# A change to a kernel

A Trainium2 kernel in Tile. Each change is traced through the code before it is run; then its result is given, and at the end why.

## The inputs

From the reference program:

~~~python
D_MODEL = 1024
BATCH = 1
SEQ = 256
DEPTH = 2
HEAD_DIM = 64
N_SB_HEADS = 12
SB_WIDTH = N_SB_HEADS * HEAD_DIM
N_MEM_HEADS = 4
MEM_WIDTH = N_MEM_HEADS * HEAD_DIM
MEM_TOKENS = 256
MIX_WIDTH = SB_WIDTH + MEM_WIDTH
POOL_WINDOWS = (2, 4, 8, 16)
N_POOL_GROUPS = len(POOL_WINDOWS)
POOL_WIDTH = SB_WIDTH
POOL_GROUP = POOL_WIDTH // N_POOL_GROUPS
D_FF = -(-8 * D_MODEL // (3 * 256)) * 256
SB_BLOCK = 128
N_A_LAYERS = DEPTH // 2
N_B_LAYERS = DEPTH - N_A_LAYERS
EPS = 1e-6
DEPTH_2 = 1
PLE_DIM = 256
RMS_EPS = 1e-6
A_HEAD_DIM = 64
A_HEADS = D_MODEL // 128
A_WIDTH = A_HEADS * A_HEAD_DIM
MOBA_BLOCK = 256
MOBA_TOPK = 3
Q_CHUNK = 16
REL_BUCKETS = 32
REL_MAX_EXACT = REL_BUCKETS // 2
REL_MAX_DIST = 128
B_HEAD_DIM = 64
B_HEADS = D_MODEL // 128
B_WIDTH = B_HEADS * B_HEAD_DIM
DECAY_RANK = 64
ICLR_RANK = 64
GN_EPS = 64e-5
A_COLS = 4 * A_WIDTH
RW_COLS = 4 * B_WIDTH + DECAY_RANK + ICLR_RANK
IN_COLS = A_COLS + RW_COLS + 2 * D_MODEL
_drawn_inputs = setup_inputs
def setup_inputs(seed=0):
    out = dict(first_inputs(seed))
    for name, value in second_inputs(seed + 1).items():
        if name != "x":
            out[name + "_2"] = value
    return out
def setup_inputs(seed=0):
    import zlib
    import numpy as np
    out = dict(_drawn_inputs(seed))
    spreads = {}
    factors = {'mem_norm': 8.0,
     'b_norm_mix': 6.059,
     'k_k_2': 13.474,
     'ln_x_b_2': 4.283,
     'kv_norm': 3.185,
     'b_norm_ffn': 4.811}
    for name, (base, spread) in spreads.items():
        noise = np.random.default_rng([zlib.crc32(name.encode()), seed]).standard_normal(out[name].shape)
        drawn = base * np.exp(spread * noise) if base else spread * noise
        out[name] = __import__('jax').numpy.asarray(drawn.astype(out[name].dtype))
    for name, factor in factors.items():
        out[name] = (out[name] * factor).astype(out[name].dtype)
    return out
~~~

## The kernel

This version passes the check below. Parts that the changes do not touch are left out, as marked.

~~~python
import math
from contextlib import ExitStack
from itertools import zip_longest
import numpy as np
import concourse.bass as bass
import concourse.tile as tile
from concourse import mybir
from concourse._compat import with_exitstack
F32 = mybir.dt.float32
F32R = mybir.dt.float32r
BF16 = mybir.dt.bfloat16
I32 = mybir.dt.int32
AF = mybir.ActivationFunctionType
ALU = mybir.AluOpType
AX = mybir.AxisListType.X
PSUM = bass.MemoryType.PSUM
DRAM = bass.MemoryType.DRAM
P = 128
T = 256
NT = 2
D = 1024
HD = 64
FF = 2816
SBW = 768
EPS = 1e-6
GN_EPS = 64e-5
WINDOWS = (2, 4, 8, 16)
TOEP = 384
GR = 2
LAG = 2
RAW, PARTS = 4, 4
SIDE = 2
# ... lines 33 to 67 left out
    off, at = {}, 0
# ... lines 69 to 73 left out
def tile_kernel(ctx: ExitStack, tc: tile.TileContext, I, const, off, out):
    nc = tc.nc
    V, S, G, PE, SP = nc.vector, nc.scalar, nc.gpsimd, nc.tensor, nc.sync
    cp = ctx.enter_context(tc.tile_pool(name="cp", bufs=1))
    wp = ctx.enter_context(tc.tile_pool(name="wp", bufs=1))
    sm = ctx.enter_context(tc.tile_pool(name="small", bufs=6))
    pacc = ctx.enter_context(tc.tile_pool(name="pacc", bufs=2, space=PSUM))
    ptr = ctx.enter_context(tc.tile_pool(name="ptr", bufs=2, space=PSUM))
    dr = ctx.enter_context(tc.tile_pool(name="dr", bufs=1, space=DRAM))
    def cload(pool, key, rows=P, r0=0):
        o, n = off[key]
        t = pool.tile([P, n], F32, name="c_" + key)
        SP.dma_start(t[r0:r0 + rows], const[r0:r0 + rows, o:o + n])
        return t
    x = [cp.tile([P, D], F32, name=f"x{t}") for t in range(NT)]
    for a in (0, 512):
        SP.dma_start(x[0][:, a:a + 512], I["x"][0, 0:P, a:a + 512])
    warm = sm.tile([P, D], BF16, name="junk", bufs=1)[:, :512]
    V.memset(warm, 0.0)
    cold = ptr.tile([P, 512], F32, name="tr")
    for _ in range(8):
        PE.matmul(cold, warm[:, :P], warm, start=True, stop=True)
    one = cp.tile([P, 1], F32, name="one")
    G.memset(one, 1.0)
    S.activation(sm.tile([P, 2], F32, name="ss")[:, 0:1], one, AF.Square)
    ident = cp.tile([P, P], F32, name="ident")
    G.affine_select(ident, one.to_broadcast([P, P]), pattern=[[1, P]], base=0, channel_multiplier=-1,
                    compare_op=ALU.is_equal, fill=0.0)
    gcol = cp.tile([P, 80], F32, name="gcol")
    gcol_at = {}
    def load_gains(names, at):
        grow = wp.tile([P, 512 * GR], F32, name="raw", bufs=RAW)[:72, :P]
        r = 0
        for name, n in names:
            src = I[name] if len(I[name].shape) == 1 else I[name][0]
            S.dma_start(grow[r:r + n], src.rearrange("(k p) -> k p", p=P))
            gcol_at[name] = at + r
            r += n
        ps = ptr.tile([P, 512], F32, name="tr")
        PE.transpose(ps[:, :r], grow[:r], ident[:r, :r])
        V.tensor_copy(gcol[:, at:at + r], ps[:, :r])
    load_gains([("a_norm_mix", 8)], 0)
    def other_gains():
        load_gains([("mem_norm", 8), ("a_norm_ffn", 8), ("kv_norm", 8), ("b_norm_mix", 8), ("b_norm_ffn", 8),
                    ("g_pre_2", 8), ("a_scale", 6), ("final_norm", 8)], 8)
        gcol_at["both"] = 72
        V.tensor_mul(gcol[:, 72:80], gcol[:, gcol_at["final_norm"]:gcol_at["final_norm"] + 8],
                     gcol[:, gcol_at["g_pre_2"]:gcol_at["g_pre_2"] + 8])
    def aux(k):
        return pacc.tile([P, 512], F32, name=f"aux{k}", bufs=2)
    def gains(name, c):
        a = gcol_at[name] + c
        return gcol[:, a:a + 1]
    def newton(y, v, h, n, V=V):
        w = sm.tile([P, 8], F32, name="rs_w")[:, :n]
        V.tensor_scalar(y.bitcast(I32), v.bitcast(I32), -0.5, 1597463007.0, op0=ALU.mult, op1=ALU.add)
        for _ in range(3):
            if n == 1:
                V.tensor_scalar(w, y, y, h, op0=ALU.mult, op1=ALU.mult)
                V.tensor_scalar(y, w, 1.5, y, op0=ALU.add, op1=ALU.mult)
            else:
                V.tensor_mul(w, y, y)
                V.tensor_mul(w, w, h)
                V.scalar_tensor_tensor(y, w, 1.5, y, op0=ALU.add, op1=ALU.mult)
        return y
    def rsqrt(v, n):
        h = sm.tile([P, 8], F32, name="rs_h")[:, :n]
        V.tensor_scalar(h, v, -0.5, None, op0=ALU.mult)
        return newton(sm.tile([P, 8], F32, name="rs_y")[:, :n], v, h, n)
    def rstd_from(y, ss, V=V):
        v = sm.tile([P, 2], F32, name="ms")
        V.tensor_scalar(v[:, 0:1], ss, 1.0 / D, EPS, op0=ALU.mult, op1=ALU.add)
        V.tensor_scalar(v[:, 1:2], ss, -0.5 / D, -0.5 * EPS, op0=ALU.mult, op1=ALU.add)
        return newton(y, v[:, 0:1], v[:, 1:2], 1, V)
    def rstd_of(src, name=None, V=V, after=None):
        ss = sm.tile([P, 2], F32, name="ss")
        junk = sm.tile([P, D], BF16, name="junk", bufs=1)
        sq = S.activation(junk, src, AF.Square, accum_out=ss[:, 0:1])
        if after is not None:
            behind(sq, after)
        y = sm.tile([P, 1], F32, name="rs_y1") if name is None else cp.tile([P, 1], F32, name=name)
        return rstd_from(y, ss[:, 0:1], V)
# ... lines 156 to 158 left out
    more = {"pool": None, "n": 0}
    def load_granule(srcs, nk, n, gain=None, k0=0):
        raw = wp.tile([P, 512 * GR], F32, name="raw", bufs=RAW)
# ... lines 162 to 165 left out
        hi = pool.tile([P, 512 * GR], F32R, name="whi", bufs=PARTS)
        lo = pool.tile([P, 512 * GR], F32R, name="wlo", bufs=PARTS)
        rv = raw[:, :nk * n].rearrange("p (k n) -> p k n", k=nk)
        at = 0
# ... lines 170 to 188 left out
    def granule(key, srcs, nk, n, gain=None, k0=0):
        if key in granules:
            return granules.pop(key)
        granules[key] = load_granule(srcs, nk, n, gain, k0)
        return granules[key]
    def mm3(acc, act, k, w, kk, first, last):
        ah, al = act
        wh, wl = w
        PE.matmul(acc, ah[:, k], wh[:, kk], start=first, stop=False)
        PE.matmul(acc, ah[:, k], wl[:, kk], start=False, stop=False)
        PE.matmul(acc, al[:, k], wh[:, kk], start=False, stop=last)
    def block(name, wsrc, kc, ranges, act, gain=None, then=None, upto=8):
        n = sum(b - a for a, b in ranges)
        acc = pacc.tile([P, 512], F32, name="acc", bufs=2)
# ... lines 203 to 212 left out
    def parts(pool, tag, kc, bufs):
        return (pool.tile([P, kc, P], F32R, name=tag + "h", bufs=bufs),
                pool.tile([P, kc, P], F32R, name=tag + "l", bufs=bufs))
    def split(dst, c0, n, src, scale=None):
        h, l = dst
        hv = h[:, c0:c0 + n].rearrange("p a b -> p (a b)")
        lv = l[:, c0:c0 + n].rearrange("p a b -> p (a b)")
        if scale is None:
            S.activation(hv, src, AF.Copy)
            V.tensor_sub(lv, src, hv.bitcast(F32))
        else:
            S.activation(hv, src, AF.Copy, scale=scale)
            V.scalar_tensor_tensor(lv, src, scale, hv.bitcast(F32), op0=ALU.mult, op1=ALU.subtract)
    def transposed(src, n, ps=None):
        if ps is None:
            ps = ptr.tile([P, 512], F32, name="tr")
        for c in range(n):
            PE.transpose(ps[:, c * P:(c + 1) * P], src[:, c * P:(c + 1) * P], ident)
        return ps[:, :n * P]
    def prep(src, dst, scale=None):
        for q in range(2):
            split(dst, 4 * q, 4, transposed(src[:, 512 * q:512 * q + 512], 4), scale)
    NOSYNC = mybir.DependencyInfo(mybir.DependencyClass.NoSync, mybir.DependencyReason.DATA)
    def log_exp_tables(after):
        ld = S.add_instruction(mybir.InstLoadActFuncSet(name=nc.get_next_instruction_name(), ins=[], outs=[],
                                                        act_func_set_id=6))
        tc.add_manual_dep(ld.ins, after.ins.name, NOSYNC, reason="tables")
        return ld
    def behind(ins, ld):
        tc.add_manual_dep(ins.ins, ld.ins.name, NOSYNC, reason="tables")
    left, right = [], []
    def open_pool(name, side="left"):
        st = ExitStack()
        p = st.enter_context(tc.tile_pool(name=name, bufs=1, side=side))
        (left if side == "left" else right).append((name, st))
        return p
    def close_pool(name):
        s_ = left if left and left[-1][0] == name else right
        assert s_[-1][0] == name, (name, s_)
        s_.pop()[1].close()
    pools = {}
    def pool_of(name, side="left"):
        if name not in pools:
            pools[name] = open_pool(name, side)
        return pools[name]
    def last_out(t, name):
        if t == NT - 1:
            close_pool(name)
            flags.add("closed " + name)
    b1 = pool_of("b1")
    ff = pool_of("ff", "right")
    def act1():
        return parts(b1, "actT", 8, 5)
    KT, MV = {}, {}
    def mem_start():
        la = pools["la"]
        mm = [la.tile([P, D], F32, name="mem", bufs=2) for _ in range(2)]
        for m in range(2):
            SP.dma_start(mm[m], I["mem"][0, m * P:(m + 1) * P, :])
        acts = [act1() for _ in range(2)]
        for m in range(2):
            prep(mm[m], acts[m])
        shared["mem"] = acts, [rstd_of(mm[m]) for m in range(2)]
    def mem_kv(layer):
        acts, rst = shared["mem"]
        KT[layer] = b1.tile([P, 2, T], F32, name=f"KT{layer}")
        MV[layer] = [b1.tile([P, 256], F32, name=f"MV{layer}{m}") for m in range(2)]
# ... lines 280 to 288 left out
        for m in range(2):
            kt = b1.tile([P, 256], F32, name="memk", bufs=2)
# ... lines 291 to 293 left out
    def mem_attention(layer, q, cat):
        qT = b1.tile([P, 2, P], F32, name="mqT")
        S.activation(qT.rearrange("p a b -> p (a b)"), transposed(q, 2), AF.Copy, scale=HD ** -0.5)
        pm = b1.tile([P, 4, T], F32, name="mP")
        nm = sm.tile([P, 4], F32, name="mnm")
        den = sm.tile([P, 4], F32, name="mden")
        scs = [aux(j) for j in range(2)]
        for pr in range(2):
# ... lines 302 to 311 left out
        rd = sm.tile([P, 4], F32, name="mrd")
        V.reciprocal(rd, den)
        pT = b1.tile([P, 2, 4, P], F32, name="mPT")
        for m in range(2):
            ps = ptr.tile([P, 512], F32, name="tr")
# ... lines 317 to 325 left out
        o = b1.tile([P, 4, HD], F32, name="mo")
# ... lines 327 to 329 left out
    def add_to_x(t, cb, acc):
        V.tensor_add(x[t][:, cb:cb + 512], acc, x[t][:, cb:cb + 512])
    def project_out(t, layer, cat, gain=None):
        for cb in range(0, D, 512):
            acc = yield from block(layer + "wo", I[layer + "_w_out"][0], 8, [(cb, cb + 512)], cat, gain, upto=6)
            add_to_x(t, cb, acc)
    def ffn(t, layer):
# ... lines 337 to 340 left out
        c = sm.tile([P, 2], F32, name="ffc", bufs=4)
        V.tensor_scalar(c[:, 0:1], r, 0.5, None, op0=ALU.mult)
        V.tensor_mul(c[:, 1:2], c[:, 0:1], r)
        NB = FF // 256
        down = None
        hT = {}
        def turn(j, th):
            hT[j] = parts(ff, "hT", 2, 4)
            split(hT[j], 0, 2, transposed(th, 2))
        for j in range(NB + 1):
            if j < NB:
                acc = yield from block(layer + "gu", wgu, 8, [(256 * j, 256 * j + 256), (FF + 256 * j, FF + 256 * j + 256)],
                                       act, layer + "_norm_ffn")
                th = ff.tile([P, 256], F32, name="th", bufs=3)
# ... lines 355 to 373 left out
    def layer_a(t):
# ... lines 375 to 380 left out
        def then():
            rst.append(rstd_of(x[t], None, G, None if t else shared["hi"]))
            if t:
                other_gains()
        proj[t] = la.tile([P, D], F32, name=f"proj{t}")
# ... lines 386 to 389 left out
        if t == 0:
            shared["pool"] = [cload(la, "pool0"), cload(la, "pool1")]
            shared["poolx"] = cload(la, "poolx", 32, 96)
            wg = la.tile([P, 8, 192], F32, name="wg")
# ... lines 394 to 408 left out
        pT = la.tile([P, 6, P], F32, name="poolT", bufs=2)
        for half in range(2):
            ps = ptr.tile([P, 512], F32, name="tr")
# ... lines 412 to 422 left out
        for half in range(2):
            ps = ptr.tile([P, 512], F32, name="tr")
# ... lines 425 to 438 left out
    def layer_b(t):
        lb = pool_of("lb")
        if t == 0:
            tri_f = cload(lb, "sbtri")
            shared["tri"] = lb.tile([P, 2, P], F32R, name="tri")
            V.tensor_copy(shared["tri"], tri_f.rearrange("p (a b) -> p a b", a=2))
            shared["id_r"] = lb.tile([P, P], F32R, name="id_r")
# ... lines 446 to 449 left out
            shared["later"] = lb.tile([P, P], F32R, name="later")
# ... lines 451 to 455 left out
        kT[t] = lb.tile([P, 6, P], F32, name=f"kT{t}")
        vs[t] = lb.tile([P, SBW], F32, name=f"vs{t}")
        qT[t] = lb.tile([P, 6, P], F32, name=f"qT{t}")
        qm = lb.tile([P, 256], F32, name=f"qm{t}")
        def to_T(dst, c0, n, acc, scale=None):
            tmp = lb.tile([P, 512], F32, name="tmp", bufs=2)
            S.activation(tmp[:, :n * P], acc, AF.Copy, scale=rst)
            ps = transposed(tmp, n)
            dv = dst[:, c0:c0 + n].rearrange("p a b -> p (a b)")
            if scale is None:
                V.tensor_copy(dv, ps)
            else:
                V.tensor_scalar(dv, ps, scale, None, op0=ALU.mult)
        def stick(p0, n, cat):
            W = n * P
            wt, ld = {}, []
            for o in (0, 64):
                c = o // 64
                zs, sp = {}, {}
                for j in range(t, -1, -1):
# ... lines 476 to 484 left out
                    e = lb.tile([P, 512], F32, name=f"sbe{c}", bufs=2)[:, :W]
# ... lines 486 to 491 left out
                    sh = lb.tile([P, 512], F32R, name=f"sph{c}", bufs=2)[:, :W]
                    sl = lb.tile([P, 512], F32R, name=f"spl{c}", bufs=2)[:, :W]
# ... lines 494 to 496 left out
                for j in range(t, -1, -1):
# ... lines 498 to 502 left out
                    w = lb.tile([P, 512], F32, name=f"sbe{c}", bufs=2).rearrange("p (a b) -> p a b", a=4)
# ... lines 504 to 535 left out
    def bcast(pool, src, n, name, bufs=1, queue=SP):
        t = pool.tile([P, n], F32, name=name, bufs=bufs)
        queue.dma_start(t, bass.AP(tensor=src.tensor, offset=src.offset, ap=[[0, P], [1, n]]))
        return t
    PITCH = 8 * TOEP
    sk = dr.tile([P, 8, TOEP], F32, name="skew")
    def distance_biases(bb):
        hot = cload(bb, "hot", 32)
        neg = cload(bb, "neg")
        rb = bb.tile([32, 16, 8], F32, name="rb")
        SP.dma_start(rb[:, 0], I["rel_bias_2"])
        G.tensor_copy(rb[:, 1:], rb[:, 0:1].to_broadcast([32, 15, 8]))
        ps = ptr.tile([P, 512], F32, name="tr")
        PE.matmul(ps[:, :TOEP], rb.rearrange("p c h -> p (c h)"), hot[:32], start=True, stop=True)
        frow = bb.tile([P, TOEP], F32, name="frow")
        V.tensor_add(frow, ps[:, :TOEP], neg)
        skv = sk.rearrange("(n c) h x -> (c h) n x", c=16)
        SP.dma_start(skv, frow[:, None, :].to_broadcast([P, 8, TOEP]))
    w_in = I["w_in_2"][0]
    E = {}
    def silu2(dst, src, wk, name):
        th = wk.tile([P, 512], F32, name=name)
        S.activation(th, src, AF.Tanh, scale=0.5)
        V.scalar_tensor_tensor(dst, th, 1.0, src, op0=ALU.add, op1=ALU.mult)
    act2, rsth = {}, {}
    bq, bva, sza, vz, rk_, by, yr = {}, {}, {}, {}, {}, {}, {}
    def second(t):
# ... lines 563 to 567 left out
        def spread(src, n):
            return bcast(el, src, n, "bc", 3)
# ... lines 570 to 574 left out
        ss = sm.tile([P, 2], F32, name="ss")
        junk = sm.tile([P, D], BF16, name="junk", bufs=1)
        S.activation(junk, x[t], AF.Square, accum_out=ss[:, 0:1])
        for n, f in enumerate(shared["fn"]):
            V.tensor_mul(x[t][:, 512 * n:512 * n + 512], x[t][:, 512 * n:512 * n + 512], f)
        junk = sm.tile([P, D], BF16, name="junk", bufs=1)
        S.activation(junk, x[t], AF.Square, accum_out=ss[:, 1:2])
        v = sm.tile([P, 8], F32, name="msf")
# ... lines 583 to 586 left out
        rst = newton(cp.tile([P, 1], F32, name=f"rst2{t}"), v[:, 2:3], v[:, 3:4], 1, G)
        G.tensor_scalar(v[:, 4:5], v[:, 0:1], -0.5, None, op0=ALU.mult)
        rf = newton(cp.tile([P, 1], F32, name=f"rstf{t}"), v[:, 0:1], v[:, 4:5], 1, G)
        rsth[t] = cp.tile([P, 1], F32, name=f"rsth{t}")
        G.tensor_scalar(rsth[t], rst, 0.5, None, op0=ALU.mult)
        shared["rf", t] = rf
        act = act2[t]
        vz[t] = r2.tile([P, D], F32, name=f"vz{t}")
        by[t] = ys_.tile([P, 512], F32, name=f"by{t}")
        yr[t] = ys_.tile([P, 4, 2, HD], F32, name=f"yr{t}")
        rk_[t] = rp.tile([P, 1152], F32, name=f"rk{t}")
        def shifted(a, b, dsts):
# ... lines 599 to 603 left out
            col = el.tile([P, 512], F32, name="prev", bufs=3)
            S.activation(col[:, :n], acc, AF.Copy, scale=rst)
            cm = el.tile([P, 512], F32, name="col", bufs=4)
# ... lines 607 to 632 left out
        if t == 0:
            shared["bkT"] = mo.tile([P, 4, T], F32, name="bkT")
        def bT(dst, acc, scale):
            tmp = mo.tile([P, 512], F32, name="btmp")
            S.activation(tmp, acc, AF.Copy, scale=rst)
            V.tensor_scalar(dst, transposed(tmp, 4).rearrange("p (a b) -> p a b", a=4), scale, None, op0=ALU.mult)
        bq[t] = mo.tile([P, 4, P], F32, name=f"bqT{t}")
# ... lines 640 to 643 left out
        bva[t] = mo.tile([P, 512], F32, name=f"bva{t}")
        S.activation(bva[t], acc, AF.Copy, scale=rst)
        acc = yield from block("win", w_in, 8, [(1536, 2048)], act, "both")
        sza[t] = mo.tile([P, 512], F32, name=f"sza{t}")
        S.activation(sza[t], acc, AF.Copy, scale=rst)
        silu2(sza[t], sza[t], mo, "btmp")
        moba(t, mo)
        gates = {nm: gp.tile([P, D], F32, name=f"{nm}{t}") for nm in ("ga", "gb")}
        def gate(n, cb):
            c0 = 4224 + n * D + cb
            acc = yield from block("win", w_in, 8, [(c0, c0 + 512)], act, "both")
            S.activation(gates[("ga", "gb")[n]][:, cb:cb + 512], acc, AF.Tanh, scale=rsth[t])
# ... lines 656 to 658 left out
        yA = [mo.tile([P, 4, P], F32R, name=f"{n}{t}") for n in ("bqT", "sza")]
        split(yA, 0, 4, transposed(by[t], 4), 0.5)
        yB = []
        def split_yB():
            if f"out{t}" in flags and not yB:
                yB.extend(ys_.tile([P, 4, P], F32R, name=f"{n}{t}") for n in ("by", "yr"))
                split(yB, 0, 4, transposed(yr[t].rearrange("p a b c -> p (a b c)"), 4), 0.5)
# ... lines 666 to 687 left out
        pin = b3.tile([P, 256], F32, name="pin", bufs=2)
        SP.dma_start(pin, I["p_2"][0, 0, t * P:(t + 1) * P, :])
        pa = parts(b3, "pT", 2, 2)
        split(pa, 0, 2, transposed(pin, 2))
        behind(V.tensor_scalar(x[t], x[t], shared["rf", t], None, op0=ALU.mult), last)
        ys = b3.tile([P, D], F32, name="yo", bufs=2)
        ss = sm.tile([P, 2], F32, name="ss")
        junk = sm.tile([P, D], BF16, name="junk", bufs=1)
# ... lines 696 to 700 left out
        r = rstd_from(sm.tile([P, 1], F32, name="rs_y1"), ss[:, 0:1])
# ... lines 702 to 704 left out
        e_t = b3.tile([P, D], F32, name=f"e{t}")
# ... lines 706 to 711 left out
        for cb in range(0, D, 512):
            acc = yield from block("pg", I["w_ple_gate_2"][0], 8, [(cb, cb + 512)], hT)
            th = b3.tile([P, 512], F32, name="gth", bufs=2)
# ... lines 715 to 722 left out
    def rwkv():
# ... lines 724 to 727 left out
        for nm, wn, bn in (("wup", "w_up_2", "w0_2"), ("aup", "a_up_2", "a0_2")):
            c[nm] = el.tile([65, 512], F32, name=nm)
            SP.dma_start(c[nm][:64], I[wn][0])
            SP.dma_start(c[nm][64:65], I[bn])
        c["cinc"] = cload(el, "cinc")
        c["half"] = cload(el, "half")
        for t in range(NT):
            yield from rwkv_elem(t, el, eo, c)
        close_pool("elem")
        close_pool("rk")
        co = pool_of("core")
        ST = co.tile([P, 4, HD], F32, name="ST")
        shared["mask"] = co.tile([P, 2, P], F32, name="mask")
        for w, op in enumerate((ALU.is_gt, ALU.is_ge)):
            G.affine_select(shared["mask"][:, w], one.to_broadcast([P, P]), pattern=[[1, P]], base=0,
                            channel_multiplier=-1, compare_op=op, fill=0.0)
        for t in range(NT):
            rwkv_base(t, co)
            yield
        rwkv_blocks(co)
        for t in range(NT):
            for tok in zip_longest(*[rwkv_factors(t, g, co) for g in range(2)]):
                if "turn" not in tok:
                    yield
        for t in range(NT):
            yield from rwkv_inverse(t, co)
        for t in range(NT):
            if t:
                scale_state(co, ST)
            for _ in zip_longest(*[rwkv_core(t, g, co, ST) for g in range(2)]):
                yield
            yield from rwkv_out(t, co)
            flags.add(f"out{t}")
        close_pool("core")
        close_pool("eo")
        flags.add("core")
    def moba(t, mo):
# ... lines 765 to 767 left out
        den = sm.tile([P, 8], F32, name="bden")
        mx = sm.tile([P, 8], F32, name="bmx")
        for g in range(2):
            bias = mo.tile([P, 4, T], F32, name="bias")
            G.dma_start(bias, bass.AP(tensor=sk.tensor, offset=sk.offset + 127 + g * TOEP,
                                       ap=[[PITCH - 1, P], [2 * TOEP, 4], [1, T]]))
            pm = bias[:, :, s0:]
            for h in range(4):
                hh = 2 * h + g
                o = 64 * g
                if h % 2 == 0:
                    sc = ptr.tile([P, 512], F32, name="tr")
                sv = sc[:, (h % 2) * 256:(h % 2) * 256 + ns]
                PE.matmul(sv, bq[t][o:o + 64, h], kT_[o:o + 64, h, :ns], start=True, stop=True)
                V.tensor_tensor_reduce(pm[:, h], sv, pm[:, h], 1.0, -3e38, ALU.add, ALU.max, mx[:, hh:hh + 1])
            V.tensor_scalar(mx[:, g:8:2], mx[:, g:8:2], -1.0, None, op0=ALU.mult)
            for h in range(4):
                hh = 2 * h + g
                S.activation(pm[:, h], pm[:, h], AF.Exp, bias=mx[:, hh:hh + 1], accum_out=den[:, hh:hh + 1])
            pT = mo.tile([P, 2, 4, P], F32, name="bPT")
            for j in range(t + 1):
                ps = ptr.tile([P, 512], F32, name="tr")
                for h in range(4):
                    PE.transpose(ps[:, h * P:(h + 1) * P], pm[:, h, j * P:(j + 1) * P], ident)
                (S.copy if j else V.tensor_copy)(pT[:, j], ps.rearrange("p (a b) -> p a b", a=4))
            po = ptr.tile([P, 512], F32, name="tr")
            for h in range(4):
                hh = 2 * h + g
                for j in range(t + 1):
                    PE.matmul(po[:, h * HD:h * HD + HD], pT[:, j, h], va[j][:, hh * HD:hh * HD + HD],
                              start=(j == 0), stop=(j == t))
            rd = sm.tile([P, 4], F32, name="brd")
            V.reciprocal(rd, den[:, g:8:2])
            V.tensor_mul(by[t].rearrange("p (h two d) -> p h two d", h=4, two=2)[:, :, g],
                         po[:, :256].rearrange("p (h d) -> p h d", h=4), rd[:, :, None].to_broadcast([P, 4, HD]))
        V.tensor_mul(by[t], by[t], sza[t])
    def h3(ap):
        return ap.rearrange("p (h d) -> p h d", h=8)
    def b8(ap):
        return ap[:, :, None].to_broadcast([P, 8, HD])
    def rwkv_elem(t, el, eo, c):
        def late(c, nm, src):
            c[nm] = bcast(el, src, 512, "bc", 3, S)
        R, K = rk_[t][:, :512], rk_[t][:, 512:1024]
        d = {}
        def tl(name):
            tag = {"lw": "col", "aa": "col", "E2": "col", "E3": "col", "E1": "prev", "kk": "prev"}.get(name, name)
            return el.tile([P, 512], F32, name=tag, bufs={"col": 4, "prev": 3}.get(tag, 1))
        wadT = el.tile([65, 2, P], F32, name="wadT")
        ps = aux(t)
# ... lines 818 to 822 left out
        kk = tl("kk")
        V.tensor_mul(kk, K, c["kkc"])
        sq = tl("sq")
# ... lines 826 to 830 left out
        S.activation(lw, pw, AF.Tanh, scale=0.5)
        cc = -0.5 * math.exp(-0.5)
        V.tensor_scalar(lw, lw, cc, cc, op0=ALU.mult, op1=ALU.add)
        pa = aux(t)
# ... lines 835 to 837 left out
        S.activation(a, pa, AF.Tanh, scale=0.5)
        V.tensor_scalar(a, a, 0.5, 0.5, op0=ALU.mult, op1=ALU.add)
# ... lines 840 to 844 left out
        S.activation(E3, pl, AF.Exp, scale=-1.0)
# ... lines 846 to 851 left out
        d["mid"] = eo.tile([P, 16], F32, name=f"mid{t}")
        V.tensor_copy(d["mid"], pm[:, :16])
        yield
        n2 = sm.tile([P, 8], F32, name="n2")
        V.reduce_sum(n2, h3(sq), axis=AX)
# ... lines 857 to 864 left out
        V.scalar_tensor_tensor(k2, k2, 1.0, K, op0=ALU.add, op1=ALU.mult)
        own = eo if t == 0 else el
        yield
        d["bt"] = own.tile([P, 512], F32, name="bt")
        d["kt"] = own.tile([P, 512], F32, name="kt")
        V.tensor_mul(d["bt"], kk, a)
        V.tensor_mul(d["bt"], d["bt"], E3)
        V.tensor_mul(d["kt"], k2, E3)
# ... lines 873 to 877 left out
        d["bon"] = pools["ys"].tile([P, 8], F32, name=f"bon{t}")
# ... lines 879 to 883 left out
        d["AR"] = eo.tile([P, 4, 2, P], F32, name=f"AR{t}")
        d["bT"] = eo.tile([P, 4, P], F32, name=f"wbT{t}")
        d["kT"] = eo.tile([P, 4, P], F32, name=f"wkT{t}")
# ... lines 887 to 891 left out
        S.activation(th, z, AF.Tanh, scale=0.5)
        d["yb"] = pools["ys"].tile([P, 512], F32, name=f"yb{t}")
# ... lines 894 to 899 left out
        E[t] = d
    lsk = [dr.tile([8, P, 32], F32, name=f"lsk{t}") for t in range(NT)]
    xsk = [dr.tile([8, P, 32], F32, name=f"xsk{t}") for t in range(NT)]
    def of_blocks(sk_):
        return sk_.rearrange("h (b r) c -> (h b) r c", r=32)
    def of_rows(sk_):
        return sk_.rearrange("h r c -> r h c")
    def rwkv_base(t, co):
        AR, bTt, d = E[t]["AR"], E[t]["bT"], E[t]
        pLs = [aux(g) for g in range(2)]
        for h in range(4):
            for g in range(2):
                o = 64 * g
                PE.matmul(pLs[g][:, h * P:(h + 1) * P], AR[o:o + 64, h, 0], bTt[o:o + 64, h], start=True, stop=True)
        Ld = co.tile([P, 8, 32], F32, name=f"Ld{t}")
        d["Lc"] = co.tile([P, 8, 32], F32, name=f"Lc{t}")
        for g in range(2):
            pv = pLs[g].rearrange("p (a b) -> p a b", a=4)
            for r in range(0, P, 32):
                S.copy(Ld[r:r + 32, 4 * g:4 * g + 4], pv[r:r + 32, :, r:r + 32])
            for r in (32, 96):
                V.tensor_copy(d["Lc"][r:r + 32, 4 * g:4 * g + 4], pv[r:r + 32, :, r - 32:r])
        G.dma_start(of_rows(lsk[t]), Ld)
    def rwkv_blocks(co):
        Lb = co.tile([64, 32, 32], F32, name="KM11")
        tb = co.tile([64, 256], F32, name="rhs0")
        for t in range(NT):
            G.dma_start(Lb[32 * t:32 * t + 32], of_blocks(lsk[t]))
        G.affine_select(Lb, Lb, pattern=[[1, 32], [-1, 32]], base=0, channel_multiplier=0, compare_op=ALU.is_gt, fill=0.0)
        for j in range(1, 31):
            n = 31 - j
            tv = tb[:, :n * j].rearrange("p (a b) -> p a b", a=n)
            G.tensor_mul(tv, Lb[:, j + 1:, j:j + 1].to_broadcast([64, n, j]), Lb[:, j:j + 1, :j].to_broadcast([64, n, j]))
            G.tensor_add(Lb[:, j + 1:, :j], Lb[:, j + 1:, :j], tv)
        G.memset(Lb.rearrange("p a b -> p (a b)")[:, ::33], 1.0)
        for t in range(NT):
            G.dma_start(of_blocks(xsk[t]), Lb[32 * t:32 * t + 32])
    def rwkv_factors(t, g, co):
        d = E[t]
        AR, bTt, kTt = d["AR"], d["bT"], d["kT"]
        o = 64 * g
        pB = aux(g)
        for h in range(4):
            PE.matmul(pB[:, h * P:(h + 1) * P], bTt[o:o + 64, h], AR[o:o + 64, h, 1], start=True, stop=True)
            yield "turn"
        d["MB", g] = co.tile([P, 4, P], F32, name=f"MB{t}{g}")
        V.tensor_mul(d["MB", g], pB.rearrange("p (a b) -> p a b", a=4), shared["mask"][:, 1:2].to_broadcast([P, 4, P]))
        yield
        d["KM", g] = co.tile([P, 4, 2, P], F32, name=f"KM{t}{g}")
        for q in range(2):
            pK = aux(g)
            for h2 in range(2):
                h = 2 * q + h2
                PE.matmul(pK[:, h2 * 256:h2 * 256 + 256], kTt[o:o + 64, h], AR[o:o + 64, h], start=True, stop=True)
                yield "turn"
            V.tensor_mul(d["KM", g][:, 2 * q:2 * q + 2], pK.rearrange("p (h w t) -> p h w t", h=2, w=2),
                         shared["mask"][:, None].to_broadcast([P, 2, 2, P]))
            yield
        pN = aux(g)
        for h in range(4):
            PE.matmul(pN[:64, h * 64:h * 64 + 64], bTt[o:o + 64, h, :64], AR[o:o + 64, h, 0, 64:], start=True, stop=True)
            yield "turn"
        d["N12", g] = co.tile([64, 4, 64], F32, name=f"N12{t}{g}")
        S.copy(d["N12", g], pN[:64, :256].rearrange("p (a b) -> p a b", a=4))
        yield
    def rwkv_inverse(t, co):
        d = E[t]
        X = co.tile([P, 8, 32], F32, name="X", bufs=2)
        Z = d["Z"] = co.tile([P, 8, 64], F32, name=f"Z{t}")
        G.memset(Z, 0.0)
        G.dma_start(X, of_rows(xsk[t]))
        for n in range(0, P, 64):
            V.transpose(Z[n:n + 32, :, 0:32], X[n:n + 32])
            V.transpose(Z[n + 32:n + 64, :, 32:64], X[n + 32:n + 64])
        yield
        T1 = co.tile([P, 8, 32], F32, name="T1")
        pt = aux(0)
        for h in range(8):
            for n in range(0, P, 64):
                PE.matmul(pt[n:n + 32, h * 32:h * 32 + 32], d["Lc"][n + 32:n + 64, h], Z[n + 32:n + 64, h, 32:64],
                          start=True, stop=True)
        for n in range(0, P, 64):
            (S.copy if n else V.tensor_copy)(T1[n:n + 32], pt[n:n + 32, :256].rearrange("p (a b) -> p a b", a=8))
        yield
        px = aux(1)
        for h in range(8):
            for n in range(0, P, 64):
                PE.matmul(px[n:n + 32, h * 32:h * 32 + 32], X[n:n + 32, h], T1[n:n + 32, h], start=True, stop=True)
        for n in range(0, P, 64):
            (S.copy if n else V.tensor_copy)(Z[n:n + 32, :, 32:64], px[n:n + 32, :256].rearrange("p (a b) -> p a b", a=8))
        yield
    def rwkv_core(t, g, co, ST):
        d = E[t]
        AR, KM, MB, N12, Z = d["AR"], d["KM", g], d["MB", g], d["N12", g], d["Z"][:, 4 * g:4 * g + 4]
        o = 64 * g
        pr_ = aux(g)
        for h in range(4):
            hh = 2 * h + g
            PE.matmul(pr_[:, h * HD:h * HD + HD], KM[:, h, 0], vz[t][:, hh * HD:hh * HD + HD], start=True, stop=(t == 0))
            if t:
                PE.matmul(pr_[:, h * HD:h * HD + HD], AR[o:o + 64, h, 0], ST[o:o + 64, h], start=False, stop=True)
        rhs = co.tile([P, 256], F32, name=f"rhs{g}")
        V.tensor_copy(rhs, pr_[:, :256])
        yield
        U = co.tile([P, 256], F32, name=f"U{g}")
        pu = aux(g)
        for h in range(4):
            PE.matmul(pu[:64, h * HD:h * HD + HD], Z[:64, h], rhs[:64, h * HD:h * HD + HD], start=True, stop=True)
        S.copy(U[:64], pu[:64, :256])
        yield
        pc = aux(g)
        for h in range(4):
            PE.matmul(pc[64:, h * HD:h * HD + HD], N12[:, h], U[:64, h * HD:h * HD + HD], start=True, stop=True)
        V.tensor_add(rhs[64:], rhs[64:], pc[64:, :256])
        yield
        pu = aux(g)
        for h in range(4):
            PE.matmul(pu[64:, h * HD:h * HD + HD], Z[64:, h], rhs[64:, h * HD:h * HD + HD], start=True, stop=True)
        S.copy(U[64:], pu[64:, :256])
        yield
        if t == 0:
            pS = aux(g)
            for h in range(4):
                hh = 2 * h + g
                so = pS[o:o + 64, h * HD:h * HD + HD]
                PE.matmul(so, d["kt"][:, hh * HD:hh * HD + HD], vz[t][:, hh * HD:hh * HD + HD], start=True, stop=False)
                PE.matmul(so, d["bt"][:, hh * HD:hh * HD + HD], U[:, h * HD:h * HD + HD], start=False, stop=True)
            S.copy(ST[o:o + 64], pS[o:o + 64, :256].rearrange("p (a b) -> p a b", a=4))
            yield
        yps = aux(g)
        for h in range(4):
            hh = 2 * h + g
            yo = yps[:, h * HD:h * HD + HD]
            PE.matmul(yo, KM[:, h, 1], vz[t][:, hh * HD:hh * HD + HD], start=True, stop=False)
            if t:
                PE.matmul(yo, AR[o:o + 64, h, 1], ST[o:o + 64, h], start=False, stop=False)
            PE.matmul(yo, MB[:, h], U[:, h * HD:h * HD + HD], start=False, stop=True)
        V.tensor_copy(yr[t][:, :, g], yps[:, :256].rearrange("p (a b) -> p a b", a=4))
    def scale_state(co, ST):
        ms = sm.tile([P, 16], F32, name="ms16")
        V.tensor_add(ms, E[0]["mid"], E[1]["mid"])
        S.activation(ms, ms, AF.Exp)
        V.tensor_mul(ST, ST, ms.rearrange("p (a b) -> p a b", b=4)[:, :, 0:1].to_broadcast([P, 4, HD]))
    def rwkv_out(t, co):
        y = yr[t].rearrange("p a b c -> p (a b c)")
        mean = sm.tile([P, 8], F32, name="gnm")
        V.reduce_sum(mean, h3(y), axis=AX)
        V.tensor_scalar(mean, mean, 1.0 / HD, None, op0=ALU.mult)
        V.tensor_sub(h3(y), h3(y), b8(mean))
        sq = co.tile([P, 512], F32, name=f"KM{t}0")
        S.activation(sq, y, AF.Square)
        yield
        var = sm.tile([P, 8], F32, name="gnv")
        V.reduce_sum(var, h3(sq), axis=AX)
        V.tensor_scalar(var, var, 1.0 / HD, GN_EPS, op0=ALU.mult, op1=ALU.add)
        rs = rsqrt(var, 8)
        yield
        V.tensor_mul(h3(y), h3(y), b8(rs))
        V.tensor_mul(y, y, vz[t][:, 512:])
        V.tensor_add(y, y, E[t]["yb"])
        yield
    def stream(t):
        yield from layer_a(t)
        yield from layer_b(t)
        yield from second(t)
    streams = [stream(t) for t in range(NT)]
    at, wait = [0] * NT, [None] * NT
    done, held = [False] * NT, [False] * NT
    side = rwkv()
    def aside(n):
        return sum(1 for _ in zip(range(n), side))
    def advance(t):
        if done[t] or (wait[t] and wait[t] not in flags):
            return False
        tok = next(streams[t], None)
        if tok is None:
# ... lines 1076 to 1087 left out
    def follow(lag):
        moved = False
        while not done[1] and at[1] < at[0] - lag:
            if not advance(1):
                break
            moved = True
            if held[1]:
                held[1] = False
                break
        return moved
# ... lines 1098 to 1108 left out
_INS = ['x', 'mem', 'mem_norm', 'a_norm_mix', 'a_w_in', 'a_w_group', 'a_scale', 'a_w_mem_kv', 'a_w_out', 'a_norm_ffn',
# ... lines 1110 to 1113 left out
def kernel(**inputs):
# ... lines 1115 to 1118 left out
    for name in _INS:
        a = np.ascontiguousarray(inputs[name])
        arrays[f"in_{name}_dram"] = a
        args[name] = nc.dram_tensor(f"in_{name}_dram", a.shape, mybir.dt.from_np(a.dtype), kind="ExternalInput").ap()
    consts, off = shape_constants()
    arrays["in_shape_constants_dram"] = consts
    cap = nc.dram_tensor("in_shape_constants_dram", consts.shape, F32, kind="ExternalInput").ap()
    out = nc.dram_tensor("out_0_dram", (1, T, D), F32, kind="ExternalOutput").ap()
# ... lines 1127 to 1131 left out
~~~

## The check

Each version is built for the chip and then run in the instruction-level simulator with its race detector on. The run must end, and the outputs must be finite and agree with the reference within bounds. A version can fail by a data race, a semaphore race, a deadlock, NaN or inf, wrong values, a read of memory that it has not written, or a refusal by the build. The simulator fills memory that was never written with NaN and refuses most reads of bytes that still belong to an earlier tile. Tile gives a tile its slot at its first write; tiles of one tag take their slots in the order in which the code first writes them, while other ready work may be reordered; a deadlock over slots is found when the kernel is built.

## Change 1, to the kernel above

~~~diff
--- before.py
+++ after.py
@@ -749,13 +749,12 @@
             for tok in zip_longest(*[rwkv_factors(t, g, co) for g in range(2)]):
                 if "turn" not in tok:
                     yield
+            yield from rwkv_sides(t, co, ST)
+        for _ in zip_longest(*[rwkv_inverse(t, co) for t in range(NT)]):
+            yield
+        for _ in zip_longest(*[rwkv_solve(t, co, ST) for t in range(NT)]):
+            yield
         for t in range(NT):
-            yield from rwkv_inverse(t, co)
-        for t in range(NT):
-            if t:
-                scale_state(co, ST)
-            for _ in zip_longest(*[rwkv_core(t, g, co, ST) for g in range(2)]):
-                yield
             yield from rwkv_out(t, co)
             flags.add(f"out{t}")
         close_pool("core")
@@ -769,8 +768,8 @@
         mx = sm.tile([P, 8], F32, name="bmx")
         for g in range(2):
             bias = mo.tile([P, 4, T], F32, name="bias")
-            G.dma_start(bias, bass.AP(tensor=sk.tensor, offset=sk.offset + 127 + g * TOEP,
-                                       ap=[[PITCH - 1, P], [2 * TOEP, 4], [1, T]]))
+            SP.dma_start(bias, bass.AP(tensor=sk.tensor, offset=sk.offset + 127 + g * TOEP,
+                                        ap=[[PITCH - 1, P], [2 * TOEP, 4], [1, T]]))
             pm = bias[:, :, s0:]
             for h in range(4):
                 hh = 2 * h + g
@@ -921,8 +920,8 @@
                 V.tensor_copy(d["Lc"][r:r + 32, 4 * g:4 * g + 4], pv[r:r + 32, :, r - 32:r])
         G.dma_start(of_rows(lsk[t]), Ld)
     def rwkv_blocks(co):
-        Lb = co.tile([64, 32, 32], F32, name="KM11")
-        tb = co.tile([64, 256], F32, name="rhs0")
+        Lb = co.tile([64, 32, 32], F32, name="Lb")
+        tb = co.tile([64, 256], F32, name="tb")
         for t in range(NT):
             G.dma_start(Lb[32 * t:32 * t + 32], of_blocks(lsk[t]))
         G.affine_select(Lb, Lb, pattern=[[1, 32], [-1, 32]], base=0, channel_multiplier=0, compare_op=ALU.is_gt, fill=0.0)
@@ -945,7 +944,7 @@
         d["MB", g] = co.tile([P, 4, P], F32, name=f"MB{t}{g}")
         V.tensor_mul(d["MB", g], pB.rearrange("p (a b) -> p a b", a=4), shared["mask"][:, 1:2].to_broadcast([P, 4, P]))
         yield
-        d["KM", g] = co.tile([P, 4, 2, P], F32, name=f"KM{t}{g}")
+        d["KM", g] = co.tile([P, 4, 2, P], F32, name=f"KM{g}")
         for q in range(2):
             pK = aux(g)
             for h2 in range(2):
@@ -972,8 +971,8 @@
             V.transpose(Z[n:n + 32, :, 0:32], X[n:n + 32])
             V.transpose(Z[n + 32:n + 64, :, 32:64], X[n + 32:n + 64])
         yield
-        T1 = co.tile([P, 8, 32], F32, name="T1")
-        pt = aux(0)
+        T1 = co.tile([P, 8, 32], F32, name=f"Ld{t}")
+        pt = aux(t)
         for h in range(8):
             for n in range(0, P, 64):
                 PE.matmul(pt[n:n + 32, h * 32:h * 32 + 32], d["Lc"][n + 32:n + 64, h], Z[n + 32:n + 64, h, 32:64],
@@ -981,72 +980,108 @@
         for n in range(0, P, 64):
             (S.copy if n else V.tensor_copy)(T1[n:n + 32], pt[n:n + 32, :256].rearrange("p (a b) -> p a b", a=8))
         yield
-        px = aux(1)
+        px = aux(t)
         for h in range(8):
             for n in range(0, P, 64):
                 PE.matmul(px[n:n + 32, h * 32:h * 32 + 32], X[n:n + 32, h], T1[n:n + 32, h], start=True, stop=True)
         for n in range(0, P, 64):
             (S.copy if n else V.tensor_copy)(Z[n:n + 32, :, 32:64], px[n:n + 32, :256].rearrange("p (a b) -> p a b", a=8))
         yield
-    def rwkv_core(t, g, co, ST):
+    def head_cols(k):
+        hh = 2 * (k % 4) + k // 4
+        return slice(hh * HD, hh * HD + HD)
+    def rwkv_sides(t, co, ST):
         d = E[t]
-        AR, KM, MB, N12, Z = d["AR"], d["KM", g], d["MB", g], d["N12", g], d["Z"][:, 4 * g:4 * g + 4]
-        o = 64 * g
-        pr_ = aux(g)
-        for h in range(4):
-            hh = 2 * h + g
-            PE.matmul(pr_[:, h * HD:h * HD + HD], KM[:, h, 0], vz[t][:, hh * HD:hh * HD + HD], start=True, stop=(t == 0))
+        v = vz[t]
+        d["rhs"] = co.tile([P, 8, HD * (t + 1)], F32, name=f"rhs{t}")
+        if t:
+            pa = aux(1)
+            for h in range(4):
+                PE.transpose(pa[:, h * P:(h + 1) * P], d["AR"][:, h, 0], ident)
+            S.copy(d["rhs"][:, :, HD:].rearrange("p (g h) e -> p h g e", g=2),
+                   pa.rearrange("p (h g e) -> p h g e", h=4, g=2))
+        pr = aux(0)
+        for k in range(8):
+            PE.matmul(pr[:, k * HD:k * HD + HD], d["KM", k // 4][:, k % 4, 0], v[:, head_cols(k)], start=True, stop=True)
+        S.copy(d["rhs"][:, :, :HD], pr.rearrange("p (k e) -> p k e", k=8))
+        yield
+        py = aux(1)
+        for k in range(8):
+            PE.matmul(py[:, k * HD:k * HD + HD], d["KM", k // 4][:, k % 4, 1], v[:, head_cols(k)], start=True, stop=True)
+        S.copy(yr[t].rearrange("p h g e -> p g h e"), py.rearrange("p (g h e) -> p g h e", g=2, h=4))
+        yield
+        if t == 0:
+            pS = aux(0)
+            for k in range(8):
+                o = 64 * (k // 4)
+                PE.matmul(pS[o:o + 64, (k % 4) * HD:(k % 4) * HD + HD], d["kt"][:, head_cols(k)], v[:, head_cols(k)],
+                          start=True, stop=True)
+            S.copy(ST, pS[:, :256].rearrange("p (a b) -> p a b", a=4))
+            yield
+    def rwkv_solve(t, co, ST):
+        d = E[t]
+        rhs, Z = d["rhs"], d["Z"]
+        w = HD * (t + 1)
+        U = co.tile([P, 8, w], F32, name=("KM1", "Lb")[t])
+        banks = [range(4 * n, 4 * n + 4) for n in range(2)] if t else [range(8)]
+        def bank(ks):
+            ps = aux(t)
+            return ps, ps[:, :len(ks) * w].rearrange("p (k e) -> p k e", e=w), slice(ks[0], ks[-1] + 1)
+        for ks in banks:
+            ps, pv, kk = bank(ks)
+            for k in ks:
+                PE.matmul(pv[:64, k - ks[0]], Z[:64, k], rhs[:64, k], start=True, stop=True)
+            S.copy(U[:64, kk], pv[:64])
+        yield
+        for ks in banks:
+            ps, pv, kk = bank(ks)
+            for k in ks:
+                PE.matmul(pv[64:, k - ks[0]], d["N12", k // 4][:, k % 4], U[:64, k], start=True, stop=True)
+            V.tensor_add(rhs[64:, kk], rhs[64:, kk], pv[64:])
+        yield
+        for ks in banks:
+            ps, pv, kk = bank(ks)
+            for k in ks:
+                PE.matmul(pv[64:, k - ks[0]], Z[64:, k], rhs[64:, k], start=True, stop=True)
+            S.copy(U[64:, kk], pv[64:])
+        yield
+        if t == 0:
+            pS = aux(t)
+            for k in range(8):
+                o = 64 * (k // 4)
+                PE.matmul(pS[o:o + 64, (k % 4) * HD:(k % 4) * HD + HD], d["bt"][:, head_cols(k)], U[:, k],
+                          start=True, stop=True)
+            ms = sm.tile([P, 16], F32, name="ms16")
+            V.tensor_add(ms, E[0]["mid"], E[1]["mid"])
+            S.activation(ms, ms, AF.Exp)
+            V.tensor_add(ST, ST, pS[:, :256].rearrange("p (a b) -> p a b", a=4))
+            V.tensor_mul(ST, ST, ms.rearrange("p (a b) -> p a b", b=4)[:, :, 0:1].to_broadcast([P, 4, HD]))
+        else:
+            pq = aux(t)
+            for k in range(8):
+                o = 64 * (k // 4)
+                PE.matmul(pq[o:o + 64, (k % 4) * P:(k % 4) * P + P], U[:, k, HD:], d["MB", k // 4][:, k % 4],
+                          start=True, stop=True)
+            Q = co.tile([P, 4, P], F32, name="KM0")
+            V.tensor_add(Q, pq.rearrange("p (a b) -> p a b", a=4), d["AR"][:, :, 1])
+        yield
+        py = aux(t)
+        for k in range(8):
+            o = 64 * (k // 4)
+            yo = py[:, k * HD:k * HD + HD]
+            PE.matmul(yo, d["MB", k // 4][:, k % 4], U[:, k, :HD], start=True, stop=(t == 0))
             if t:
-                PE.matmul(pr_[:, h * HD:h * HD + HD], AR[o:o + 64, h, 0], ST[o:o + 64, h], start=False, stop=True)
-        rhs = co.tile([P, 256], F32, name=f"rhs{g}")
-        V.tensor_copy(rhs, pr_[:, :256])
-        yield
-        U = co.tile([P, 256], F32, name=f"U{g}")
-        pu = aux(g)
-        for h in range(4):
-            PE.matmul(pu[:64, h * HD:h * HD + HD], Z[:64, h], rhs[:64, h * HD:h * HD + HD], start=True, stop=True)
-        S.copy(U[:64], pu[:64, :256])
-        yield
-        pc = aux(g)
-        for h in range(4):
-            PE.matmul(pc[64:, h * HD:h * HD + HD], N12[:, h], U[:64, h * HD:h * HD + HD], start=True, stop=True)
-        V.tensor_add(rhs[64:], rhs[64:], pc[64:, :256])
-        yield
-        pu = aux(g)
-        for h in range(4):
-            PE.matmul(pu[64:, h * HD:h * HD + HD], Z[64:, h], rhs[64:, h * HD:h * HD + HD], start=True, stop=True)
-        S.copy(U[64:], pu[64:, :256])
-        yield
-        if t == 0:
-            pS = aux(g)
-            for h in range(4):
-                hh = 2 * h + g
-                so = pS[o:o + 64, h * HD:h * HD + HD]
-                PE.matmul(so, d["kt"][:, hh * HD:hh * HD + HD], vz[t][:, hh * HD:hh * HD + HD], start=True, stop=False)
-                PE.matmul(so, d["bt"][:, hh * HD:hh * HD + HD], U[:, h * HD:h * HD + HD], start=False, stop=True)
-            S.copy(ST[o:o + 64], pS[o:o + 64, :256].rearrange("p (a b) -> p a b", a=4))
-            yield
-        yps = aux(g)
-        for h in range(4):
-            hh = 2 * h + g
-            yo = yps[:, h * HD:h * HD + HD]
-            PE.matmul(yo, KM[:, h, 1], vz[t][:, hh * HD:hh * HD + HD], start=True, stop=False)
-            if t:
-                PE.matmul(yo, AR[o:o + 64, h, 1], ST[o:o + 64, h], start=False, stop=False)
-            PE.matmul(yo, MB[:, h], U[:, h * HD:h * HD + HD], start=False, stop=True)
-        V.tensor_copy(yr[t][:, :, g], yps[:, :256].rearrange("p (a b) -> p a b", a=4))
-    def scale_state(co, ST):
-        ms = sm.tile([P, 16], F32, name="ms16")
-        V.tensor_add(ms, E[0]["mid"], E[1]["mid"])
-        S.activation(ms, ms, AF.Exp)
-        V.tensor_mul(ST, ST, ms.rearrange("p (a b) -> p a b", b=4)[:, :, 0:1].to_broadcast([P, 4, HD]))
+                PE.matmul(yo, Q[o:o + 64, k % 4], ST[o:o + 64, k % 4], start=False, stop=True)
+        yv = yr[t].rearrange("p h g e -> p g h e")
+        V.tensor_add(yv, yv, py.rearrange("p (g h e) -> p g h e", g=2, h=4))
+        yield
     def rwkv_out(t, co):
         y = yr[t].rearrange("p a b c -> p (a b c)")
         mean = sm.tile([P, 8], F32, name="gnm")
         V.reduce_sum(mean, h3(y), axis=AX)
         V.tensor_scalar(mean, mean, 1.0 / HD, None, op0=ALU.mult)
         V.tensor_sub(h3(y), h3(y), b8(mean))
-        sq = co.tile([P, 512], F32, name=f"KM{t}0")
+        sq = co.tile([P, 512], F32, name=f"MB{t}0")
         S.activation(sq, y, AF.Square)
         yield
         var = sm.tile([P, 8], F32, name="gnv")
~~~

### Trace

1. Hunks in order.
- `rwkv`: adds `rwkv_sides` after each tile's factors; inverse and solve of both tiles interleave through `zip_longest`.
- `moba`: the bias DMA moves from G to SP.
- `rwkv_blocks`: tags `KM11`, `rhs0` become `Lb`, `tb`.
- `rwkv_factors`: tag `KM{t}{g}` becomes `KM{g}`.
- `rwkv_inverse`: `T1` takes tag `Ld{t}`; `pt`, `px` use `aux(t)`.
- `rwkv_core` and `scale_state` give way to `rwkv_sides` and `rwkv_solve`: `rhs{t}`, `U` (tags `KM1`, `Lb`), `Q` (`KM0`), `ST`, `yr[t]`, `aux0`/`aux1`.
- `rwkv_out`: `sq` takes tag `MB{t}0`.

2. Bias DMA. It is a plain fp32 copy with a contiguous last dim `[1, T]`, 512 runs of 1 KiB, legal for HWDGE. `sk` is a pool tile and the AP still names `sk.tensor`, so the read-after-write edge is unchanged. The lines of `moba` and `rwkv` that set up pools are partly left out.

3. Slots; can a one-buffer tag deadlock?
- `KM0`: KM(0,0), KM(1,0), then `Q`. KM(0,g) is read only in `rwkv_sides(0)`, traced before factors of t=1. `Q` is written after `rwkv_sides(1)`, the last reader of KM(1,0).
- `KM1`: KM(0,1), KM(1,1), then `U` of t=0, likewise after `rwkv_sides(1)`.
- `Lb`: last read by the DMA to `xsk`, then `U` of t=1 ([P,8,128], 4 KiB, the same bytes per partition as `Lb`).
- `Ld{t}`: last read by `G.dma_start(of_rows(lsk[t]), Ld)`, then `T1`.
- `MB{t}0`: last read in `rwkv_solve`, then `sq`.
- `aux`: in `rwkv_sides`, `rwkv_inverse` and `rwkv_solve` every tile is read out within the segment that allocates it. At t=1 two banks per segment fit `bufs=2`.

Each new writer follows all readers of the previous holder in program order, so no cycle forms.

4. Space in `core`, KiB per partition. Old: ST 1, mask 1, Ld 2, Lc 2, KM 16, rhs 2, MB 8, N12 4, X 2, Z 4, T1 1, U 2 = 45. New: ST 1, mask 1, Ld 2, Lc 2, Lb 4, tb 1, KM 8, MB 8, N12 4, X 2, Z 4, rhs0 2, rhs1 4 = 43. The pool shrinks by 2 KiB, and PSUM tags are unchanged.

5. First writes.
- `rhs` t=0 is [P,8,64], fully written from `pr`. For t=1, [P,8,128]: `:HD` from `pr`, `HD:` from `pa`.
- `yr[t]` is written whole in `rwkv_sides`.
- `pS`: k=0..3 fill partitions 0-63, columns 0-255; k=4..7 fill partitions 64-127. `S.copy(ST, pS[:, :256]...)` covers all of `ST`.
- `U[:64]` is written in segment 1, `U[64:]` in segment 3, and whole reads come in segment 4.
- Interleave: segment 4 of t=0 finishes `ST` (add, then scale) before segment 5 of t=1 reads it.

Every read has a writer under its own name.

6. Index and algebra. `head_cols(k)`: k=0 gives hh=0, k=3 gives 6, k=4 gives 1, k=7 gives 7, matching `2*h+g` with k=4g+h, the order used by `Z[:, 4*g:4*g+4]`. `AR[:, h, 0]` is [(g e), tokens]; its transpose gives columns (g e), and both rearranges read `p h g e`. The solve is linear, so U = U1 + U2·ST, where U2 solves the `AR0` columns. The old y is KM1ᵀv + AR1ᵀST + MBᵀU. `pq` = U2ᵀ·MB ([e, token], partitions `o:o+64`), Q = pq + AR1, so QᵀST = MBᵀU2·ST + AR1ᵀST. The sum agrees. `ST` = (ktᵀv + btᵀU)·exp(ms), the same as before.

7. Operand legality. Moving widths are 64 or 128; t=1 banks hold 4×128 = 512 fp32, one bank. Every vector add takes one PSUM input. `V.tensor_add(rhs[64:, kk], rhs[64:, kk], pv[64:])` starts all operands at partition 64. Rearranged copies have three free dims. PSUM outputs are fp32.

8. Written-bits in the last `py` at t=1. For k=0: start=True over columns 0-63, then the `Q` matmul accumulates. k=1's start clears the bank's bits only after k=0's group is closed. Groups never interleave, so the sums are right as flags go.

9. Row tiles sharing a bank. The Trainium skill's page "PSUM — Partial Sum Buffer" states that different row tiles may not access one bank at the same time, and that two such writes of one tiling mode into one bank and quadrant collide. Two TensorE instructions get queue order only under Tile, which does not cover different row tiles. The passing code keeps to this: `pLs = [aux(g) ...]` and `aux(g)` in `rwkv_core` give row base 0 and row base 64 separate banks. Where `rwkv_inverse` mixes row bases in one bank, outputs `pt[n:n + 32]` lie in different quadrants.

New matmuls by row base and output:
- `pr`, `py`, `pS` in sides: K=128, full rows.
- solve segment 1: rows 0-63 into partitions 0-63; segment 2: rows 0-63 into 64-127; segment 3: rows 64-127 into 64-127. One row tile per PSUM tile.
- `pS`, `pq` in segment 4: K=128, column tiles only.
- segment 5, t=1: `PE.matmul(yo, Q[o:o + 64, k % 4], ST[o:o + 64, k % 4], ...)` with `o = 64 * (k // 4)`. k=0..3 use rows 0-63, k=4..7 use rows 64-127, and all write `py`, one bank, all 128 partitions.

So one PSUM tile now takes writes from both 64-row tiles in the same quadrants.

10. Does anything separate them? The PE sequence is MB3 (full), Q3 (rows 0-63, columns 192-255), MB4 (full, columns 256-319), Q4 (rows 64-127, columns 256-319). A full-array matmul stands between Q3 and Q4, and it occupies rows of both halves. The page "TensorE: Matmul & The Clock Gate" states that matmuls start and end in program order and that weight loads overlap only across differing row groups. That suggests MB4 parts the two in practice. It does not state that a full-row matmul fences row tiles, and no semaphore is placed: Q3 and Q4 are both TensorE instructions, which get queue order only under Tile. The rule asks for software synchronization between different row tiles on one bank, and the code gives neither a wait nor a separate PSUM tile. The suspicion stays open, with MB4 as the only thing that could close it.

11. Remaining places. `rwkv_out` reads `yr[t]` after the final `V.tensor_add(yv, yv, ...)`; `flags.add(f"out{t}")` still follows it. The removed blocks held no manual dependency. The number of yields changes, and the driver lines in `advance` are left out.

12. Weighing. Slots, space, first writes, flags and algebra all close on quoted lines. One access does not: the t=1 `Q`·`ST` matmuls from row bases 0 and 64 into the single bank `py`, where the old code used `aux(g)` per row half. Nothing earlier fails, so this is the first candidate fault; the interposed full matmul leaves a real chance of passing. The forecast is a PSUM bank conflict reported as a race.

Verdict before the run: it fails with a data race (chance of passing: 42 in 100).

### Result

The version failed with a data race.

~~~text
PsumBankConflict: PSUM bank conflict (core 0): PE WRITE(aux1_7454) and the earlier PE WRITE(aux1_7454) both use PSUM bank 4, partitions 0-31, and nothing orders them: the earlier instruction is PE instruction #3626 and engine PE is only synchronized with PE instructions through #3603. PSUM collision: two Tensor Engine matmuls from different row tiles (stationary operands at SBUF partitions 0 and 64, tiling mode 64x128) write the same PSUM bank quadrant (partitions 0-127 and 0-127) without ordering. The PE array runs different row tiles of one tiling mode concurrently; on trn2 this is NRT error 1004 (PSUM_COLLISION) at 4 or more fp32 columns per matmul and silently wrong sums at 1-2 columns.
Prior Instruction I-7462 :  PE Matmult out=[dt.float32@aux1_7454_set+192:[[512, 128], [1, 64]]] in=[dt.float32@ST_6586_set+192:[[256, 64], [1, 64]], dt.float32@KM0_7420_set+384:[[512, 64], [1, 128]]] start_tensor_calc=False stop_tensor_calc=True tile_size=(64, 128) tile_position=(0, 0) 
Current Instruction I-7464 :  PE Matmult out=[dt.float32@aux1_7454_set+256:[[512, 128], [1, 64]]] in=[dt.float32@ST_6586_set+16384:[[256, 64], [1, 64]], dt.float32@KM0_7420_set+32768:[[512, 64], [1, 128]]] start_tensor_calc=False stop_tensor_calc=True tile_size=(64, 128) tile_position=(64, 0) 
~~~

## Trying a fix

Step 9 already found this fault. The message's out columns `+192` and `+256` are k=3 and k=4 of `PE.matmul(yo, Q[o:o + 64, k % 4], ...)`, tile positions (0, 0) and (64, 0), in the one `py` tile `aux1_7454`. Give each row half its own PSUM tile; for the checker the full matmul between them orders nothing.

~~~diff
--- before.py
+++ after.py
@@ -1066,13 +1066,14 @@
             V.tensor_add(Q, pq.rearrange("p (a b) -> p a b", a=4), d["AR"][:, :, 1])
         yield
-        py = aux(t)
-        for k in range(8):
-            o = 64 * (k // 4)
-            yo = py[:, k * HD:k * HD + HD]
-            PE.matmul(yo, d["MB", k // 4][:, k % 4], U[:, k, :HD], start=True, stop=(t == 0))
-            if t:
-                PE.matmul(yo, Q[o:o + 64, k % 4], ST[o:o + 64, k % 4], start=False, stop=True)
-        yv = yr[t].rearrange("p h g e -> p g h e")
-        V.tensor_add(yv, yv, py.rearrange("p (g h e) -> p g h e", g=2, h=4))
+        for g in range(2):
+            py = aux(t)
+            o = 64 * g
+            for h in range(4):
+                yo = py[:, h * HD:h * HD + HD]
+                PE.matmul(yo, d["MB", g][:, h], U[:, 4 * g + h, :HD], start=True, stop=(t == 0))
+                if t:
+                    PE.matmul(yo, Q[o:o + 64, h], ST[o:o + 64, h], start=False, stop=True)
+            yv = yr[t][:, :, g]
+            V.tensor_add(yv, yv, py[:, :256].rearrange("p (a b) -> p a b", a=4))
         yield
     def rwkv_out(t, co):
~~~

Rows 0-63 and 64-127 of `Q` and `ST` now feed two `aux(t)` tiles, which fit `bufs=2`; a reused slot waits for the vector or scalar read of its last tile. Only full-row matmuls share a tile with each half, as in the old `rwkv_core`. Columns 0-255 of each tile are written before the add. SBUF use is unchanged. The remaining risk is a later fault in `rwkv_out` or the left-out driver lines that the first one hid. Chance of passing: 89 in 100.

The patched version passed the check.

The run confirms that one `aux(t)` tile per row half ends the reported conflict and that no later fault stops the check; the patched version was not run on a chip. This cures the fault: the two row tiles no longer share a bank. At t=0, where no `Q` matmul runs, the split into two tiles and two adds was not needed; it gives up the single eight-head add there. The printed code shows no other place to mend.

## Why change 1 failed

The rule is in the Trainium skill's page "PSUM — Partial Sum Buffer": different row tiles may not access one bank at once, and software must synchronize them. The removed `rwkv_core` had 64-row matmuls of the same kind, protected by `aux(g)`, one tile per row half. On a chip that page gives error 1004 for such a collision at 4 or more columns; these write 64. Whether the interposed full-row matmul happens to part them there is not run.

The trace in hindsight. The forecast was right, by the real cause. Steps 9 and 10 decide the case, and both hold: one found the shared tile, the other the exact pair. Step 7's "Every vector add takes one PSUM input" is too wide, without harm: `V.tensor_add(ms, E[0]["mid"], E[1]["mid"])` takes none, and what holds is at most one. Its "Rearranged copies have three free dims" is too wide as well: the copies out of `pr` and into `ST` have two, so three is the most. The space totals of step 4 recount to 45 and 43. The result settles the doubt of step 10 for the checker: the full-row `MB` matmul does not count as ordering; that step's "parts the two in practice" was a guess, and stays not run on a chip. The patched version keeps the tags, first writes and algebra of steps 3, 5 and 6, and its pass bears them out in the simulator. Steps 2 and 11 rested partly on left-out lines. No second fault showed.

To carry over. When a change merges per-group PSUM tiles into one bank, list the start partition of each matmul's SBUF operands and the quadrants it writes. Matmuls of one tiling mode from different row tiles into the same bank and quadrant need separate PSUM tiles or a wait or an explicit drain, and the checker does not take a full-row matmul between them as ordering.
